# Expert stage: the layernorm-statistics handshake between Vector and GpSimd, and the signal that the down-projection weights are ready for the tensor engine

A Trainium2 kernel in raw Bass, reviewed for correctness before it was run.

## The reference

~~~python
import jax, jax.numpy as jnp
from jax import lax
import numpy as np
D_MODEL = 1024
BATCH = 1
SEQ = 4096
DEPTH = 1
CHUNK = 64
N_META = 16
WINDOW = 128
WIN_CHUNKS = WINDOW // CHUNK
HEAD_DIM = 64
N_Q_HEADS = 8
N_KV_HEADS = 2
Q_PER_KV = N_Q_HEADS // N_KV_HEADS
ATTN_WIDTH = N_Q_HEADS * HEAD_DIM
KV_WIDTH = N_KV_HEADS * HEAD_DIM
CONV_WIDTH = D_MODEL // 2
CONV_K = 3
N_BRANCH = 2
N_GROUPS = 4
EXPERTS_PER_GROUP = 8
N_EXPERTS = N_GROUPS * EXPERTS_PER_GROUP
TOP_K = 2
EXPERT_HIDDEN = D_MODEL // 2
LN_EPS = 1e-5
NEG_INF = -1e30
IN_WIDTHS = (ATTN_WIDTH, KV_WIDTH, KV_WIDTH, CONV_WIDTH, CONV_WIDTH, CONV_WIDTH, N_BRANCH * D_MODEL)
IN_COLS = sum(IN_WIDTHS)
IN_SPLITS = tuple(int(c) for c in np.cumsum(IN_WIDTHS)[:-1])
kernel_name = "hybrid_swa_sink_shortconv_hiermoe_deepnorm"
def _layernorm(x, g, b):
    xf = x.astype(jnp.float32)
    mu = jnp.mean(xf, axis=-1, keepdims=True)
    var = jnp.mean(jnp.square(xf - mu), axis=-1, keepdims=True)
    y = (xf - mu) * lax.rsqrt(var + LN_EPS) * g.astype(jnp.float32) + b.astype(jnp.float32)
    return y.astype(x.dtype)
def _alibi_slopes():
    s = 2.0 ** (-8.0 * (np.arange(N_Q_HEADS) + 1) / N_Q_HEADS)
    return jnp.asarray(s, dtype=jnp.float32).reshape(N_KV_HEADS, Q_PER_KV)
def _alibi_bias(qpos, kpos, valid):
    dist = jnp.abs(qpos[:, :, None] - kpos[:, None, :]).astype(jnp.float32)
    bias = -_alibi_slopes()[:, :, None, None, None] * dist
    return jnp.where(valid[:, None, :], bias, NEG_INF)
def _sink_attend(q, k, v, bias, sinks):
    s = jnp.einsum('bnqkgd,bnskd->bkgnqs', q.astype(jnp.float32), k.astype(jnp.float32))
    s = s * (HEAD_DIM ** -0.5) + bias
    sink = sinks.astype(jnp.float32).reshape(N_KV_HEADS, Q_PER_KV)[None, :, :, None, None, None]
    sink = jnp.broadcast_to(sink, s.shape[:-1] + (1,))
    p = jax.nn.softmax(jnp.concatenate([s, sink], axis=-1), axis=-1)[..., :-1]
    o = jnp.einsum('bkgnqs,bnskd->bnqkgd', p, v.astype(jnp.float32))
    return o.astype(q.dtype)
def _window_attention(q, k, v, sinks):
    B, L, _ = q.shape
    S = L - N_META
    nc = S // CHUNK
    q = q.reshape(B, L, N_KV_HEADS, Q_PER_KV, HEAD_DIM)
    k = k.reshape(B, L, N_KV_HEADS, HEAD_DIM)
    v = v.reshape(B, L, N_KV_HEADS, HEAD_DIM)
    qm, km, vm = q[:, :N_META], k[:, :N_META], v[:, :N_META]
    mpos = jnp.arange(N_META)
    bias_m = _alibi_bias(mpos[None], mpos[None], jnp.ones((1, N_META), dtype=bool))
    o_meta = _sink_attend(qm[:, None], km[:, None], vm[:, None], bias_m, sinks)[:, 0]
    qr = q[:, N_META:].reshape(B, nc, CHUNK, N_KV_HEADS, Q_PER_KV, HEAD_DIM)
    kr = k[:, N_META:].reshape(B, nc, CHUNK, N_KV_HEADS, HEAD_DIM)
    vr = v[:, N_META:].reshape(B, nc, CHUNK, N_KV_HEADS, HEAD_DIM)
    shifts = list(range(WIN_CHUNKS - 1, 0, -1))
    def _band(t, tm):
        pad = ((0, 0), (0, 0), (0, 0), (0, 0), (0, 0))
        parts = [jnp.broadcast_to(tm[:, None], (B, nc, N_META, N_KV_HEADS, HEAD_DIM))]
        for j in shifts:
            parts.append(jnp.pad(t, ((0, 0), (j, 0)) + pad[2:])[:, :nc])
        parts.append(t)
        return jnp.concatenate(parts, axis=2)
    kb, vb = _band(kr, km), _band(vr, vm)
    cidx = jnp.arange(nc)[:, None]
    cpos = N_META + cidx * CHUNK + jnp.arange(CHUNK)[None]
    kpos = jnp.concatenate([jnp.broadcast_to(mpos[None], (nc, N_META))]
                           + [cpos - j * CHUNK for j in shifts] + [cpos], axis=1)
    valid = jnp.concatenate([jnp.ones((nc, N_META), dtype=bool)]
                            + [jnp.broadcast_to(cidx >= j, (nc, CHUNK)) for j in shifts]
                            + [jnp.ones((nc, CHUNK), dtype=bool)], axis=1)
    o_real = _sink_attend(qr, kb, vb, _alibi_bias(cpos, kpos, valid), sinks)
    return jnp.concatenate([o_meta.reshape(B, N_META, ATTN_WIDTH),
                            o_real.reshape(B, S, ATTN_WIDTH)], axis=1)
def _causal_depthwise_conv(u, w):
    return lax.conv_general_dilated(u, w[:, None, :].astype(u.dtype), window_strides=(1,),
                                    padding=[(CONV_K - 1, 0)],
                                    dimension_numbers=('NWC', 'WIO', 'NWC'),
                                    feature_group_count=u.shape[-1])
def _mixer(h, w_in, sinks, conv_w, w_attn_out, w_conv_out, w_o):
    proj = h @ w_in
    q, k, v, cb, cc, ch, gates = jnp.split(proj, IN_SPLITS, axis=-1)
    y_attn = _window_attention(q, k, v, sinks) @ w_attn_out
    y_conv = (cb * _causal_depthwise_conv(cc * ch, conv_w)) @ w_conv_out
    g = jax.nn.sigmoid(gates.astype(jnp.float32)).astype(h.dtype)
    g_attn, g_conv = jnp.split(g, N_BRANCH, axis=-1)
    return (g_attn * y_attn + g_conv * y_conv) @ w_o
def _hier_moe(h, w_rg, b_rg, w_re, b_re, w_gate, w_up, w_down):
    B, L, D = h.shape
    xt = h.reshape(-1, D)
    T = xt.shape[0]
    g_prob = jax.nn.softmax((xt @ w_rg + b_rg).astype(jnp.float32), axis=-1)
    g_top, g_idx = lax.top_k(g_prob, 1)
    e_logits = (xt @ w_re + b_re).astype(jnp.float32).reshape(T, N_GROUPS, EXPERTS_PER_GROUP)
    sel = jnp.broadcast_to(g_idx[:, :, None], (T, 1, EXPERTS_PER_GROUP))
    e_in = jnp.take_along_axis(e_logits, sel, axis=1)[:, 0]
    e_top, e_loc = lax.top_k(e_in, TOP_K)
    weight = g_top * jax.nn.softmax(e_top, axis=-1)
    eid = (g_idx * EXPERTS_PER_GROUP + e_loc).reshape(-1)
    tok = jnp.repeat(jnp.arange(T), TOP_K)
    order = jnp.argsort(eid)
    sizes = jnp.bincount(eid, length=N_EXPERTS).astype(jnp.int32)
    tok_s = tok[order]
    xs = xt[tok_s]
    a = jax.nn.silu(lax.ragged_dot(xs, w_gate, sizes)) * lax.ragged_dot(xs, w_up, sizes)
    ys = lax.ragged_dot(a, w_down, sizes) * weight.reshape(-1)[order][:, None].astype(h.dtype)
    out = jnp.zeros_like(xt).at[tok_s].add(ys)
    return out.reshape(B, L, D)
def setup_inputs(seed: int = 0) -> dict:
    key = jax.random.key(seed)
    ks = jax.random.split(key, 24)
    f32 = jnp.float32
    beta = (8.0 * DEPTH) ** -0.25
    nrm = lambda k, shape, s: jax.random.normal(k, shape, f32) * s
    D = D_MODEL
    col_scale = np.ones((IN_COLS,), np.float32)
    v0 = ATTN_WIDTH + KV_WIDTH
    col_scale[v0:v0 + KV_WIDTH] = beta
    w_in = nrm(ks[2], (DEPTH, D, IN_COLS), D ** -0.5) * jnp.asarray(col_scale)
    return {
        "x": nrm(ks[0], (BATCH, SEQ, D), 1.0),
        "meta_tokens": nrm(ks[1], (N_META, D), 1.0),
        "ln0_g": 1.0 + nrm(ks[3], (D,), 0.02),
        "ln0_b": nrm(ks[4], (D,), 0.02),
        "w_in": w_in,
        "attn_sinks": nrm(ks[5], (DEPTH, N_Q_HEADS), 1.0),
        "conv_w": nrm(ks[6], (DEPTH, CONV_K, CONV_WIDTH), CONV_K ** -0.5),
        "w_attn_out": nrm(ks[7], (DEPTH, ATTN_WIDTH, D), beta * ATTN_WIDTH ** -0.5),
        "w_conv_out": nrm(ks[8], (DEPTH, CONV_WIDTH, D), beta * CONV_WIDTH ** -0.5),
        "w_o": nrm(ks[9], (DEPTH, D, D), beta * D ** -0.5),
        "ln1_g": 1.0 + nrm(ks[10], (DEPTH, D), 0.02),
        "ln1_b": nrm(ks[11], (DEPTH, D), 0.02),
        "w_router_group": nrm(ks[12], (DEPTH, D, N_GROUPS), D ** -0.5),
        "b_router_group": nrm(ks[13], (DEPTH, N_GROUPS), 0.01),
        "w_router_expert": nrm(ks[14], (DEPTH, D, N_EXPERTS), D ** -0.5),
        "b_router_expert": nrm(ks[15], (DEPTH, N_EXPERTS), 0.01),
        "w_exp_gate": nrm(ks[16], (DEPTH, N_EXPERTS, D, EXPERT_HIDDEN), D ** -0.5),
        "w_exp_up": nrm(ks[17], (DEPTH, N_EXPERTS, D, EXPERT_HIDDEN), D ** -0.5),
        "w_exp_down": nrm(ks[18], (DEPTH, N_EXPERTS, EXPERT_HIDDEN, D), beta * EXPERT_HIDDEN ** -0.5),
        "ln2_g": 1.0 + nrm(ks[19], (DEPTH, D), 0.02),
        "ln2_b": nrm(ks[20], (DEPTH, D), 0.02),
    }
def reference(x, meta_tokens, ln0_g, ln0_b, w_in, attn_sinks, conv_w, w_attn_out, w_conv_out,
              w_o, ln1_g, ln1_b, w_router_group, b_router_group, w_router_expert,
              b_router_expert, w_exp_gate, w_exp_up, w_exp_down, ln2_g, ln2_b):
    alpha = (2.0 * DEPTH) ** 0.25
    B = x.shape[0]
    meta = jnp.broadcast_to(meta_tokens[None].astype(x.dtype), (B, N_META, D_MODEL))
    h = _layernorm(jnp.concatenate([meta, x], axis=1), ln0_g, ln0_b)
    for l in range(DEPTH):
        mix = _mixer(h, w_in[l], attn_sinks[l], conv_w[l], w_attn_out[l], w_conv_out[l], w_o[l])
        h = _layernorm(alpha * h + mix, ln1_g[l], ln1_b[l])
        ffn = _hier_moe(h, w_router_group[l], b_router_group[l], w_router_expert[l],
                        b_router_expert[l], w_exp_gate[l], w_exp_up[l], w_exp_down[l])
        h = _layernorm(alpha * h + ffn, ln2_g[l], ln2_b[l])
    return h[:, N_META:]
_drawn_inputs = setup_inputs
def setup_inputs(seed=0):
    import zlib
    import numpy as np
    out = dict(_drawn_inputs(seed))
    spreads = {}
    factors = {'meta_tokens': 64.0,
     'attn_sinks': 33.031,
     'b_router_group': 27.268,
     'b_router_expert': 22.361,
     'ln2_g': 8.065,
     'ln2_b': 8.377,
     'w_attn_out': 4.239}
    for name, (base, spread) in spreads.items():
        noise = np.random.default_rng([zlib.crc32(name.encode()), seed]).standard_normal(out[name].shape)
        drawn = base * np.exp(spread * noise) if base else spread * noise
        out[name] = __import__('jax').numpy.asarray(drawn.astype(out[name].dtype))
    for name, factor in factors.items():
        out[name] = (out[name] * factor).astype(out[name].dtype)
    return out
~~~

## The kernel before

This version failed with a data race:

~~~text
RaceCondition: Single-core race (core 0)
WRITE(e_moments) without proper synchronization with prior op READ(e_moments) which is Pool instruction #380, but this WRITE is only synchronized with Pool instructions through #373.
Prior Instruction I-5753 :  PL TensorScalarPtr out=[dt.float32@e_rstd_set:[[1, 128], [1, 1]]] in=[dt.float32@e_moments_set+1:[[2, 128], [1, 1]], 0.000007071067811865476] op0=AluOpType.add reverse0=False op1=AluOpType.bypass reverse1=False apply_transpose=False is_tensor_scalar_addr=False is_scalar_tensor_tensor=False is_tensor_tensor_scan=False negate_second_output=False  update:S[e_rstd_made]++1
Current Instruction I-6201 : DVE BNStatsAggregate out=[dt.float32@e_moments_set:[[2, 128], [1, 2]]] in=[dt.float32@e_stats_set:[[12, 128], [1, 12]]]  update:S[e_moments_made]++1
~~~

Parts that the change does not touch are left out, as marked.

~~~python
import concourse.bass as bass
from concourse import mybir
from contextlib import ExitStack
import math
FP32 = mybir.dt.float32
F32R = mybir.dt.float32r
I32 = mybir.dt.int32
ALU = mybir.AluOpType
ACT = mybir.ActivationFunctionType
AX = mybir.AxisListType.X
P = 128
ALPHA = 2.0 ** 0.25
LN_EPS = 1e-5
NEG_INF = -1e30
CHUNK = 64
HEAD = 64
HEADS = 8
PAIRS = HEADS // 2
TAPS = 3
TOK = 512
TILES = TOK // P
BOTH = 1024
NOWHERE = 65536.0
def hold(eng, sem, value):
    eng.wait_ge(sem, value)
    eng.nop(nofuse=True)
def layernorm_stats(v, rows, x, stats, moments, ln_step, step0, ln_moments):
    half = x.shape[1] // 2
    v.bn_stats(stats[0:rows, 0, :], x[:, 0:half])
    v.bn_stats(stats[0:rows, 1, :], x[:, half:2 * half]).then_inc(ln_step, 1)
    hold(v, ln_step, step0 + 1)
    v.bn_aggr(moments[0:rows, :], stats[0:rows, :, :]).then_inc(ln_moments, 1)
def rsqrt(po, rows, moments, rstd, minus_half, ln_rstd, count):
# ... lines 34 to 36 left out
def mixer(nc, t, x, w_in, w_attn_out, w_conv_out, w_o, h1, logits):
    D = x.shape[1]
    S = x.shape[0]
    KD = D // P
    BLOCKS = S // TOK
    AW = w_attn_out.shape[0]
    CW = w_conv_out.shape[0]
    KA, KC = AW // P, CW // P
    KVW = 128
    META = t["meta"].shape[0]
    PREV = META + CHUNK
    KEYS = PREV + P
    G, E = t["w_rg"].shape[1], t["w_re"].shape[1]
    L = G + E
# ... lines 51 to 66 left out
    N = len(strips)
    RAW = 5
# ... lines 69 to 72 left out
    UNITS = 2 * TILES
# ... lines 74 to 80 left out
    NOUT = len(outputs)
# ... lines 82 to 98 left out
    with ExitStack() as ctx:
        def sb(name, shape, dt=FP32):
            return ctx.enter_context(nc.sbuf_tensor(name, shape, dt))
        def sem(name):
            return ctx.enter_context(nc.semaphore(name))
# ... lines 104 to 164 left out
        banks = [ctx.enter_context(nc.psum_tensor(f"bank{i}", [P, TOK], FP32)) for i in range(8)]
# ... lines 166 to 168 left out
        with ExitStack() as c1, nc.Block() as block:
            def sem1(name):
                return c1.enter_context(nc.semaphore(name))
# ... lines 172 to 372 left out
        RT_AT = {MIX0 + i: i for i in range(TILES + 1)}
        LGT_AT, LG_AT = MIX0 + TILES + 1, MIX0 + TILES + 2
        X_AT = {MIX0 + 8 + i: i for i in range(TILES)}
        LN0_AT = {MIX0 + 8 + 3 * i: i for i in range(TILES)}
        HX_AT = {WO0 - 1 + i: i for i in range(2 * TILES)}
        LNS = 2 * TILES
# ... lines 379 to 383 left out
        with nc.Block() as block:
            @block.sync
            def _(sp):
                def load(s, b):
                    hold(sp, lo_ready, b * N + s + 1)
                    for dst, src in strip_dmas(*strips[s % N], raw[:, s % RAW, :]):
                        sp.dma_start(dst, src).then_inc(raw_in[s % RAW], 16)
                load(0, 0)
                with sp.Fori(0, BLOCKS) as b:
                    for s in range(N):
                        load(s + 1, b)
                        if s - 3 in LN1_AT:
                            i1 = LN1_AT[s - 3]
                            hold(sp, ln_done, b * LNS + i1 + 1)
                            for at in (0, TOK + S):
                                sp.dma_start(h1[bass.ds(b * TOK + (at + i1 * P), P), :], h[:, i1, :])\
                                  .then_inc(h1_out[i1], 16)
                        if s in X_AT:
                            i1 = X_AT[s]
                            hold(sp, h_copied, b * TILES + i1 + 1)
                            nxt = (b + 1) % BLOCKS
                            sp.dma_start(xs[:, i1, :], x[bass.ds(nxt * TOK + i1 * P, P), :]).then_inc(x_in[i1], 16)
# ... lines 406 to 413 left out
            def _(po):
                def deviation(n, i1):
                    hold(po, ln_moments, n + 1)
                    rsqrt(po, P, moments[:, i1, :], rstd[:, i1, :], minus_half, ln_rstd, 2 * n)
                def scale(n, i1, rows, gain, shift):
# ... lines 419 to 422 left out
                with po.Fori(0, BLOCKS) as b:
# ... lines 424 to 428 left out
                    for i1 in range(TILES):
                        hold(po, h1_out[i1], 32 * b + 32)
                        hold(po, rt_ready, b * 2 * TILES + 2 * i1 + 2)
                        po.tensor_copy(h[:, i1, :], xs[:, i1, :]).then_inc(h_copied, 1)
                    for i1 in range(TILES):
# ... lines 434 to 525 left out
            DVE_STEPS = 3 * UNITS + TILES + 2 * TILES + 4 * KC
            @block.vector
            def _(v):
# ... lines 529 to 542 left out
                def take_logits(b, block_of):
                    v.wait_ge(lg_ready, b + 1)
                    v.tensor_tensor(logits[:, bass.ds(block_of * TILES, TILES), :],
                                    quad[1][:, 0:TILES * L].rearrange("p (t l) -> p t l", l=L),
                                    b_r[:, :].unsqueeze(1).to_broadcast([P, TILES, L]), ALU.add).then_inc(lg_taken, 1)
                v.sem_inc(lo_ready, RAW)
                v.sem_inc(strip_done, 2)
                v.sem_inc(pj_taken[0], 1)
                v.sem_inc(pj_taken[1], 1)
                v.sem_inc(wo_taken, 1)
                v.sem_inc(hx_lo, 1)
                v.wait_ge(hi_ready, 1)
                v.tensor_tensor(w_lo[:, 0, :], raw[:, 0, :], w_hi[:, 0, :].bitcast(FP32), ALU.subtract)\
                 .then_inc(lo_ready, 1)
                with v.Fori(0, BLOCKS) as b:
# ... lines 558 to 578 left out
                    for s, (kind, i) in enumerate(strips):
# ... lines 580 to 655 left out
                        if kind == "cb":
                            got, taken, count = output(s)
                            v.tensor_tensor(work[3][:, 0:TOK], got, work[1][:, 0:TOK], ALU.mult).then_inc(taken, 1)
                            v.wait_ge(taken, count)
                            v.sem_inc(z_ready, 1)
                        if kind == "out":
                            taken_by_act(s - 1)
# ... lines 663 to 716 left out
            def _(pe):
                def product(out, hi, lo, x_hi, x_lo, first, last):
                    pe.matmul(out, hi, x_hi, start=first, stop=False)
                    pe.matmul(out, hi, x_lo, start=False, stop=False)
                    return pe.matmul(out, lo, x_hi, start=False, stop=last)
                def router_rows(b, i):
                    pe.wait_ge(ln_done, b * LNS + i + 1)
# ... lines 724 to 738 left out
                def router_logits(b):
                    hold(pe, lgT_taken, b + 1)
                    for i in range(TILES):
                        mm = pe.transpose(quad[1][:, i * L:(i + 1) * L], logitsT[0:L, i * P:(i + 1) * P],
# ... lines 743 to 873 left out
def route(nc, t, logits, keep):
    NT = logits.shape[1]
    G, E = t["w_rg"].shape[1], t["w_re"].shape[1]
    EG = E // G
    L = G + E
    row_index, slot_weight, bounds, slot_tiles = keep
    MT = slot_tiles
    SECOND = TOK + NT * P
    with ExitStack() as ctx:
        def sb(name, shape, dt=FP32):
            return ctx.enter_context(nc.sbuf_tensor(name, shape, dt))
        def sem(name):
            return ctx.enter_context(nc.semaphore(name))
# ... lines 887 to 905 left out
        earlier = sb("r_earlier", [P, NT, E])
        total = sb("r_total", [P, E])
        tiles_i, tiles_f = sb("r_tiles_i", [P, E], I32), sb("r_tiles_f", [P, E])
        upto, first = sb("r_upto", [P, E]), sb("r_first", [P, E])
# ... lines 910 to 912 left out
        OH = 8
        hot_lo, hot_hi = sb("r_hot_lo", [P, OH, P]), sb("r_hot_hi", [P, OH, MT])
        listed = sb("r_listed", [P, OH, 2, MT])
        ranks = [ctx.enter_context(nc.psum_tensor(f"r_rank{i}", [P, TOK], FP32)) for i in range(2)]
        totals = [ctx.enter_context(nc.psum_tensor(f"r_totals{i}", [P, TOK], FP32)) for i in range(2)]
# ... lines 918 to 928 left out
        with nc.Block() as block:
# ... lines 930 to 969 left out
            def _(v):
# ... lines 971 to 1028 left out
                for q in range(1, NT):
                    link(v.tensor_tensor(earlier[:, q, :], earlier[:, q - 1, :], tot(q - 1), ALU.add))
                link(v.tensor_tensor(total[:, :], earlier[:, NT - 1, :], tot(NT - 1), ALU.add))
                link(v.tensor_scalar(tiles_i[:, :], total[:, :], float(P - 1), None, ALU.add))
                link(v.tensor_scalar(tiles_i[:, :], tiles_i[:, :], P.bit_length() - 1, None, ALU.arith_shift_right))
                link(v.tensor_copy(tiles_f[:, :], tiles_i[:, :]))
# ... lines 1035 to 1038 left out
                v.tensor_copy(bounds[:, 1, :], upto[:, :])
                v.scalar_tensor_tensor(out=bounds[:, 4, :], in0=upto[:, :], scalar=float(BOTH), in1=first[:, :],
                                       op0=ALU.mult, op1=ALU.add)
                v.tensor_scalar(bounds[:, 2, 0:E - 1], upto[:, 0:E - 1], -1.0, None, ALU.add)
# ... lines 1043 to 1062 left out
                for j in range(2 * NT):
                    if j % 3:
                        number_tile(v, j, hi_made_dve)
                    if j >= OH:
                        v.wait_ge(hots_used, j - OH + 1)
                    v.tensor_scalar(hot_lo[:, j % OH, :], count_up[:, :], in_tile[:, j:j + 1], None, ALU.is_equal)\
                     .then_inc(lo_made, 1)
                v.wait_ge(listed_up, 1)
                v.tensor_copy(slot_weight[:, 2:], ranks[0][:, MT:2 * MT])
                link(v.tensor_copy(code[:, :], ranks[0][:, 0:MT]))
                v.tensor_copy(row_index[:, 2:, 1], code[:, :])
                v.tensor_scalar(over_out[:, :], code[:, :], float(SECOND), NOWHERE, ALU.is_lt, ALU.mult)
                v.tensor_scalar(over_part[:, :], code[:, :], float(SECOND), NOWHERE, ALU.is_ge, ALU.mult)
                link(v.tensor_scalar(second[:, :], code[:, :], float(SECOND), float(SECOND), ALU.is_ge, ALU.mult))
                v.tensor_tensor(row_index[:, 2:, 0], code[:, :], second[:, :], ALU.subtract)
                v.scalar_tensor_tensor(out=row_index[:, 2:, 3], in0=code[:, :], scalar=-float(SECOND + TOK),
                                       in1=over_out[:, :], op0=ALU.add, op1=ALU.add)
                link(v.scalar_tensor_tensor(out=over_part[:, :], in0=code[:, :], scalar=float(SECOND),
                                            in1=over_part[:, :], op0=ALU.add, op1=ALU.add))
                link(v.tensor_scalar(code[:, :], code[:, :], 1.0, NOWHERE, ALU.is_lt, ALU.mult))
                v.tensor_tensor(row_index[:, 2:, 2], over_part[:, :], code[:, :], ALU.add)
            @block.tensor
            def _(pe):
                pe.wait_ge(tables, 4)
                pe.wait_ge(both_ready, 1)
                flat = both[:, :, :].rearrange("p t e -> p (t e)")
                for q in range(2):
                    pe.matmul(ranks[q][:, :], before[:, :], flat[:, q * TOK:(q + 1) * TOK], start=True, stop=True)
                    mm = pe.matmul(totals[q][:, :], ones[:, :], flat[:, q * TOK:(q + 1) * TOK], start=True, stop=True)
                mm.then_inc(counted, 1)
                for j in range(2 * NT):
                    pe.wait_ge(lo_made, j + 1)
                    pe.wait_ge(worth_made, j + 1)
                    mm = pe.matmul(ranks[0][:, 0:2 * MT], hot_lo[:, j % OH, :],
                                   listed[:, j % OH, :, :].rearrange("p q t -> p (q t)"),
                                   start=(j == 0), stop=(j == 2 * NT - 1))
                    if j < 2 * NT - 1:
                        mm.then_inc(hots_used, 1)
                mm.then_inc(listed_up, 1)
def experts(nc, t, h1, out, keep):
    S, D = out.shape
    E, _, F = t["w_gate"].shape
    KD, KF = D // P, F // P
    row_index, slot_weight, bounds, MT = keep
    least = 2 * S // P
    GC = KD * F // D
    CH = 3 * GC
    DC = CH - 2 * GC
    KC = KD // GC
    def chunk(e, c):
        if c < 2 * GC:
            w, j = (t["w_gate"], c) if c < GC else (t["w_up"], c - GC)
            return w[bass.ds(e, 1), j * KC * P:(j + 1) * KC * P, :].rearrange("o (k p) n -> p (o k) n", p=P)
        j = c - 2 * GC
        return t["w_down"][bass.ds(e, 1), j * P:(j + 1) * P, :].rearrange("o p n -> p (o n)")
    with ExitStack() as ctx:
        def sb(name, shape, dt=FP32):
            return ctx.enter_context(nc.sbuf_tensor(name, shape, dt))
        def sem(name):
            return ctx.enter_context(nc.semaphore(name))
        raw = sb("e_raw", [P, CH, D])
        w_hi, w_lo = sb("e_w_hi", [P, CH, D], F32R), sb("e_w_lo", [P, CH, D], F32R)
        rows = sb("e_rows", [P, D])
        xT_hi, xT_lo = sb("e_xT_hi", [P, KD, P], F32R), sb("e_xT_lo", [P, KD, P], F32R)
        act = sb("e_act", [P, F])
        prod = sb("e_prod", [P, F])
        aT_hi, aT_lo = sb("e_aT_hi", [P, KF, P], F32R), sb("e_aT_lo", [P, KF, P], F32R)
        base, both, done = sb("e_base", [P, D]), sb("e_both", [P, D]), sb("e_done", [P, D])
        finished = sb("e_finished", [P, D])
        gain, shift = sb("e_gain", [P, D]), sb("e_shift", [P, D])
        stats, moments = sb("e_stats", [P, 2, 6]), sb("e_moments", [P, 2])
        rstd = sb("e_rstd", [P, 1])
        minus_half = sb("e_minus_half", [P, 1])
        x_at, y_at, out_at = sb("e_x_at", [P, 1], I32), sb("e_y_at", [P, 2], I32), sb("e_out_at", [P, 1], I32)
        ident = sb("e_ident", [P, P])
        bank = [ctx.enter_context(nc.psum_tensor(f"e_bank{i}", [P, TOK], FP32)) for i in range(8)]
        gate_p, up_p, aT_p, tp, yp = bank[0], bank[1], bank[2], bank[4:6], bank[6:8]
        raw_in = [sem(f"e_raw_in{c}") for c in range(CH)]
        hi_ready, lo_ready = sem("e_hi_ready"), sem("e_lo_ready")
        down_hi, down_lo = sem("e_down_hi"), sem("e_down_lo")
        gate_ready, up_ready = sem("e_gate_ready"), sem("e_up_ready")
        act_ready, prod_ready = sem("e_act_ready"), sem("e_prod_ready")
        aT_ready, a_hi, a_ready = sem("e_aT_ready"), sem("e_a_hi"), sem("e_a_ready")
        rows_in, x_at_set = sem("e_rows_in"), sem("e_x_at_set")
        y_at_set, out_at_set = sem("e_y_at_set"), sem("e_out_at_set")
        t_ready, t_hi, t_lo = sem("e_t_ready"), sem("e_t_hi"), sem("e_t_lo")
        y_ready, y_taken = sem("e_y_ready"), sem("e_y_taken")
        ident_ready, zeros_ready = sem("e_ident_ready"), sem("e_zeros_ready")
        consts_in = sem("e_consts_in")
        base_in, part_out, rows_out = sem("e_base_in"), sem("e_part_out"), sem("e_rows_out")
        stats_made, moments_made, rstd_made, centred, finish = (
            sem("e_stats_made"), sem("e_moments_made"), sem("e_rstd_made"), sem("e_centred"), sem("e_finish"))
        def tiles_of(eng, e):
            return [eng.value_load(bounds[0:1, q, bass.ds(e, 1)], min_val=0, max_val=top)
                    for q, top in ((0, MT - 1), (1, MT - 1), (2, MT))]
        def count_tiles(eng):
            return eng.value_load(bounds[0:1, 1, E - 1:E], min_val=least, max_val=MT - 2)
        def split_count(e, c, high):
            if c < 2 * GC:
                return (hi_ready if high else lo_ready), e * 2 * GC + c + 1
            return (down_hi if high else down_lo), e * DC + c - 2 * GC + 1 + DC
        with nc.Block() as block:
            @block.sync
            def _(sp):
                def load(e, c):
                    dst = raw[:, c, :]
                    if c < 2 * GC:
                        dst = dst.rearrange("p (k n) -> p k n", k=KC)
                    sp.dma_start(dst, chunk(e, c)).then_inc(raw_in[c], 16)
                for c in range(CH):
                    if c == GC:
                        sp.wait_ge(rows_in, 16)
                    load(0, c)
                for dst, row in ((gain, t["ln2_g"]), (shift, t["ln2_b"])):
                    sp.dma_start(dst[:, :], row.unsqueeze(0).to_broadcast([P, D])).then_inc(consts_in, 16)
                with sp.Fori(0, E - 1) as e:
                    for c in range(CH):
                        hold(sp, *split_count(e, c, False))
                        load(e + 1, c)
            @block.gpsimd
            def _(po):
                po.memset(ident[:, :], 0.0).then_inc(ident_ready, 1)
                po.wait_ge(ident_ready, 1)
                po.affine_select(out=ident[:, :], in_=ident[:, :], compare_op=ALU.not_equal, fill=1.0, base=0,
                                 pattern=[[-1, P]], channel_multiplier=1).then_inc(ident_ready, 1)
                po.memset(minus_half[:, :], -0.5)
                total = count_tiles(po)
                def gather_rows(g):
                    hold(po, t_ready, g * 2)
                    po.tensor_copy(x_at[:, :], row_index[:, bass.ds(g + 2, 1), 0]).then_inc(x_at_set, 1)
                    hold(po, x_at_set, g + 1)
                    po.indirect_dma_start(out=rows[:, :], out_offset=None, in_=h1[0:TOK + S, :],
                                          in_offset=bass.IndirectOffsetOnAxis(ap=x_at[:, 0:1], axis=0))\
                      .then_inc(rows_in, 16)
                    hold(po, rows_in, g * 16 + 16)
                def gather_base(g):
                    po.tensor_copy(y_at[:, :], row_index[:, bass.ds(g + 2, 1), 1:3].rearrange("p o q -> p (o q)"))\
                      .then_inc(y_at_set, 1)
                    hold(po, y_at_set, g + 2)
                    po.indirect_dma_start(out=base[:, :], out_offset=None, in_=h1[:, :],
                                          in_offset=bass.IndirectOffsetOnAxis(ap=y_at[:, 0:1], axis=0))\
                      .then_inc(base_in, 16)
                def store_part(g):
                    hold(po, y_taken, g * 2 + 6)
                    po.indirect_dma_start(out=h1[:, :],
                                          out_offset=bass.IndirectOffsetOnAxis(ap=y_at[:, 1:2], axis=0),
                                          in_=both[:, :], in_offset=None,
                                          bounds_check=h1.shape[0] - 1, oob_is_err=False).then_inc(part_out, 16)
                def deviation(g):
                    hold(po, moments_made, g + 2)
                    po.tensor_scalar(rstd[:, :], moments[:, 1:2], LN_EPS / (ALPHA * ALPHA), None, ALU.add)\
                      .then_inc(rstd_made, 1)
                    hold(po, rstd_made, g * 2 + 5)
                    po.tensor_tensor(rstd[:, :], rstd[:, :], minus_half[:, :], ALU.pow).then_inc(rstd_made, 1)
                def store_rows(g):
                    po.tensor_copy(out_at[:, :], row_index[:, bass.ds(g + 2, 1), 3]).then_inc(out_at_set, 1)
                    hold(po, out_at_set, g + 3)
                    hold(po, finish, g + 3)
                    po.indirect_dma_start(out=out[:, :],
                                          out_offset=bass.IndirectOffsetOnAxis(ap=out_at[:, 0:1], axis=0),
                                          in_=finished[:, :], in_offset=None,
                                          bounds_check=S - 1, oob_is_err=False).then_inc(rows_out, 16)
                gather_rows(0)
                gather_base(-1)
                po.indirect_dma_start(out=finished[:, :], out_offset=None, in_=h1[:, :],
                                      in_offset=bass.IndirectOffsetOnAxis(ap=y_at[:, 0:1], axis=0))\
                  .then_inc(rows_out, 16)
                gather_rows(1)
                with po.Fori(0, total) as g:
                    gather_rows(g + 2)
                    store_rows(g - 2)
                    store_part(g - 1)
                    deviation(g - 1)
                    hold(po, part_out, g * 16 + 16)
                    gather_base(g)
                store_rows(total - 2)
                deviation(total - 1)
                store_rows(total - 1)
                hold(po, rows_out, total * 16 + 48)
            @block.scalar
            def _(a):
                def evacuate(count):
                    for half in range(2):
                        a.wait_ge(t_ready, count + half + 1)
                        a.activation(xT_hi[:, 4 * half:4 * half + 4, :],
                                     tp[half][:, :].rearrange("p (k c) -> p k c", k=4), ACT.Copy).then_inc(t_hi, 1)
                def split_hi(e, c):
                    a.wait_ge(raw_in[c], e * 16 + 16)
                    a.activation(w_hi[:, c, :], raw[:, c, :], ACT.Copy).then_inc(split_count(e, c, True)[0], 1)
                a.sem_inc(down_hi, DC)
                for c in range(2 * GC):
                    if c == GC:
                        evacuate(0)
                    split_hi(0, c)
                with a.Fori(0, E) as e:
                    lo, hi, swap = tiles_of(a, e)
                    with a.Fori(lo, hi) as g:
                        a.wait_ge(gate_ready, g + 1)
                        a.activation(act[:, :], gate_p[:, :], ACT.Silu).then_inc(act_ready, 1)
                        with a.If(g == swap):
                            for c in range(GC):
                                split_hi(e + 1, c)
                        evacuate(g * 2 + 2)
                        with a.If(g == swap):
                            for c in range(GC, 2 * GC):
                                split_hi(e + 1, c)
                        a.wait_ge(aT_ready, g + 1)
                        a.activation(aT_hi[:, :, :], aT_p[:, :].rearrange("p (k c) -> p k c", k=KF), ACT.Copy)\
                         .then_inc(a_hi, 1)
                        with a.If(g == lo):
                            a.wait_ge(y_ready, g * 2 + 2)
                            for c in range(2 * GC, CH):
                                split_hi(e, c)
            @block.vector
            def _(v):
                def evacuate(hi_count):
                    for half in range(2):
                        v.wait_ge(t_hi, hi_count + half + 1)
                        part = slice(4 * half, 4 * half + 4)
                        v.tensor_tensor(xT_lo[:, part, :], tp[half][:, :].rearrange("p (k c) -> p k c", k=4),
                                        xT_hi[:, part, :].bitcast(FP32), ALU.subtract).then_inc(t_lo, 1)
                def split_lo(e, c):
                    v.wait_ge(*split_count(e, c, True))
                    v.tensor_tensor(w_lo[:, c, :], raw[:, c, :], w_hi[:, c, :].bitcast(FP32), ALU.subtract)\
                     .then_inc(split_count(e, c, False)[0], 1)
                def add_base(g):
                    v.wait_ge(base_in, g * 16 + 32)
                    for half in range(2):
                        v.wait_ge(y_ready, g * 2 + 3 + half)
                        part = slice(half * TOK, (half + 1) * TOK)
                        v.scalar_tensor_tensor(out=both[:, part], in0=yp[half][:, :],
                                               scalar=slot_weight[:, bass.ds(g + 2, 1)], in1=base[:, part],
                                               op0=ALU.mult, op1=ALU.add).then_inc(y_taken, 1)
                    for half in range(2):
                        v.wait_ge(y_taken, g * 2 + 5 + half)
                        ins = v.bn_stats(stats[:, half, :], both[:, half * TOK:(half + 1) * TOK])
                    ins.then_inc(stats_made, 1)
                    hold(v, stats_made, g + 2)
                    v.bn_aggr(moments[:, :], stats[:, :, :]).then_inc(moments_made, 1)
                def normalise(g):
                    v.wait_ge(moments_made, g + 3)
                    v.scalar_tensor_tensor(out=done[:, :], in0=both[:, :], scalar=moments[:, 0:1], in1=gain[:, :],
                                           op0=ALU.subtract, op1=ALU.mult).then_inc(centred, 1)
                    v.wait_ge(centred, g + 3)
                    v.wait_ge(rstd_made, g * 2 + 6)
                    v.wait_ge(rows_out, g * 16 + 48)
                    v.scalar_tensor_tensor(out=finished[:, :], in0=done[:, :], scalar=rstd[:, 0:1],
                                           in1=shift[:, :], op0=ALU.mult, op1=ALU.add).then_inc(finish, 1)
                total = count_tiles(v)
                v.memset(aT_hi[:, :, :].bitcast(FP32), 0.0)
                v.memset(aT_lo[:, :, :].bitcast(FP32), 0.0).then_inc(a_ready, 1)
                for c in range(2 * GC, CH):
                    v.memset(w_hi[:, c, :].bitcast(FP32), 0.0)
                    v.memset(w_lo[:, c, :].bitcast(FP32), 0.0).then_inc(down_lo, 1)
                v.memset(both[:, :], 0.0)
                v.memset(moments[:, :], 0.0).then_inc(moments_made, 1)
                v.memset(rstd[:, :], 0.0).then_inc(rstd_made, 2)
                v.sem_inc(y_taken, 2)
                v.wait_ge(consts_in, 32)
                for c in range(2 * GC):
                    if c == GC:
                        evacuate(0)
                    split_lo(0, c)
                with v.Fori(0, E) as e:
                    lo, hi, swap = tiles_of(v, e)
                    with v.Fori(lo, hi) as g:
                        with v.If(g == swap):
                            for c in range(GC):
                                split_lo(e + 1, c)
                        v.wait_ge(act_ready, g + 1)
                        v.wait_ge(up_ready, g + 1)
                        v.tensor_tensor(prod[:, :], up_p[:, :], act[:, :], ALU.mult).then_inc(prod_ready, 1)
                        evacuate(g * 2 + 2)
                        normalise(g - 2)
                        with v.If(g == swap):
                            for c in range(GC, 2 * GC):
                                split_lo(e + 1, c)
                        v.wait_ge(a_hi, g + 1)
                        v.tensor_tensor(aT_lo[:, :, :], aT_p[:, :].rearrange("p (k c) -> p k c", k=KF),
                                        aT_hi[:, :, :].bitcast(FP32), ALU.subtract).then_inc(a_ready, 1)
                        add_base(g - 1)
                        with v.If(g == lo):
                            for c in range(2 * GC, CH):
                                split_lo(e, c)
                normalise(total - 2)
                add_base(total - 1)
                normalise(total - 1)
            @block.tensor
            def _(pe):
                def product(out_p, hi, lo, x_hi, x_lo, first, last):
                    pe.matmul(out_p, hi, x_hi, start=first, stop=False)
                    pe.matmul(out_p, hi, x_lo, start=False, stop=False)
                    return pe.matmul(out_p, lo, x_hi, start=False, stop=last)
                def transposes(rows_count):
                    pe.wait_ge(rows_in, rows_count)
                    for half in range(2):
                        for k in range(4):
                            c = (4 * half + k) * P
                            mm = pe.transpose(tp[half][:, k * P:(k + 1) * P], rows[:, c:c + P], ident[:, :])
                        mm.then_inc(t_ready, 1)
                def down(g, splits):
                    pe.wait_ge(a_ready, g + 2)
                    pe.wait_ge(y_taken, g * 2 + 4)
                    for j in range(KF):
                        pe.wait_ge(down_lo, splits + j + 1)
                        for half in range(2):
                            w = slice(half * TOK, (half + 1) * TOK)
                            mm = product(yp[half][:, :], aT_hi[:, j, :], aT_lo[:, j, :],
                                         w_hi[:, 2 * GC + j, w], w_lo[:, 2 * GC + j, w], j == 0, j == KF - 1)
                            if j == KF - 1:
                                mm.then_inc(y_ready, 1)
                total = count_tiles(pe)
                pe.wait_ge(ident_ready, 2)
                transposes(16)
                with pe.Fori(0, E) as e:
                    span = pe.value_load(bounds[0:1, 4, bass.ds(e, 1)], min_val=1, max_val=BOTH * MT - 1)
                    lo, hi = span % BOTH, span // BOTH
                    with pe.Fori(lo, hi) as g:
                        pe.wait_ge(t_lo, g * 2 + 2)
                        for out_p, c0, ready in ((gate_p, 0, gate_ready), (up_p, GC, up_ready)):
                            for k in range(KD):
                                c = c0 + k // KC
                                w = slice((k % KC) * F, (k % KC + 1) * F)
                                if k % KC == 0:
                                    pe.wait_ge(*split_count(e, c, False))
                                mm = product(out_p[:, 0:F], xT_hi[:, k, :], xT_lo[:, k, :], w_hi[:, c, w],
                                             w_lo[:, c, w], k == 0, k == KD - 1)
                            mm.then_inc(ready, 1)
                        transposes(g * 16 + 32)
                        down(g - 1, (e + (g - lo + BOTH - 1) // BOTH) * DC)
                        pe.wait_ge(prod_ready, g + 1)
                        for j in range(KF):
                            mm = pe.transpose(aT_p[:, j * P:(j + 1) * P], prod[:, j * P:(j + 1) * P], ident[:, :])
                        mm.then_inc(aT_ready, 1)
                down(total - 1, E * DC)
def encoder_block(nc, x, meta_tokens, ln0_g, ln0_b, w_in, attn_sinks, conv_w, w_attn_out, w_conv_out, w_o,
                  ln1_g, ln1_b, w_router_group, b_router_group, w_router_expert, b_router_expert,
                  w_exp_gate, w_exp_up, w_exp_down, ln2_g, ln2_b, out):
    x2, out2 = x[0], out[0]
    S, D = x2.shape
    E = w_router_expert.shape[2]
    NT = S // P
    slot_tiles = 2 * NT + E + 1
    slot_tiles += slot_tiles % 2
    t = dict(meta=meta_tokens, ln0_g=ln0_g, ln0_b=ln0_b, ln1_g=ln1_g[0], ln1_b=ln1_b[0], ln2_g=ln2_g[0],
             ln2_b=ln2_b[0], sinks=attn_sinks[0], conv_w=conv_w[0], w_rg=w_router_group[0],
             b_rg=b_router_group[0], w_re=w_router_expert[0], b_re=b_router_expert[0],
             w_gate=w_exp_gate[0], w_up=w_exp_up[0], w_down=w_exp_down[0])
    h1 = nc.dram_tensor("h1_rows", [2 * (TOK + S), D], FP32).ap()
    with ExitStack() as ctx:
        def sb(name, shape, dt=FP32):
            return ctx.enter_context(nc.sbuf_tensor(name, shape, dt))
        logits = sb("logits", [P, NT, w_router_group.shape[2] + E])
        mixer(nc, t, x2, w_in[0], w_attn_out[0], w_conv_out[0], w_o[0], h1, logits)
        keep = (sb("row_index", [P, slot_tiles + 2, 4], I32), sb("slot_weight", [P, slot_tiles + 2]),
                sb("bounds", [P, 5, E], I32), slot_tiles)
        route(nc, t, logits, keep)
        experts(nc, t, h1, out2, keep)
_INS = ["x", "meta_tokens", "ln0_g", "ln0_b", "w_in", "attn_sinks", "conv_w", "w_attn_out", "w_conv_out", "w_o",
        "ln1_g", "ln1_b", "w_router_group", "b_router_group", "w_router_expert", "b_router_expert",
        "w_exp_gate", "w_exp_up", "w_exp_down", "ln2_g", "ln2_b"]
def kernel(**inputs):
    import numpy as _np
    import concourse.bacc as _bacc
    from concourse import mybir as _mybir
    from concourse.bass_utils import run_bass_kernel_spmd as _run
    nc = _bacc.Bacc("TRN2", target_bir_lowering=False, num_devices=1)
    arrays, args = {}, []
    for name in _INS:
        a = _np.ascontiguousarray(inputs[name])
        arrays[f"in_{name}_dram"] = a
        args.append(nc.dram_tensor(f"in_{name}_dram", a.shape, _mybir.dt.from_np(a.dtype), kind="ExternalInput").ap())
    shape = arrays["in_x_dram"].shape
    args.append(nc.dram_tensor("out_0_dram", shape, _mybir.dt.float32, kind="ExternalOutput").ap())
    encoder_block(nc, *args)
    r = _run(nc, [arrays], core_ids=[0])
    return r.results[0]["out_0_dram"]
~~~

## The change

The expert loop is a software pipeline. For each tile, Vector adds the weighted expert output to its base row and takes mean and variance, GpSimd turns the variance into a reciprocal deviation, and Vector normalises one trip later. The change makes GpSimd wait for the statistics of the tile it is about to process. It also replaces the tensor engine's per-chunk waits on `down_lo`, whose targets needed register division, with one per-tile counter, `down_set`, that Vector raises once the current expert's down weights are split.

~~~diff
--- before.py
+++ after.py
@@ -1138,9 +1138,9 @@
         bank = [ctx.enter_context(nc.psum_tensor(f"e_bank{i}", [P, TOK], FP32)) for i in range(8)]
         gate_p, up_p, aT_p, tp, yp = bank[0], bank[1], bank[2], bank[4:6], bank[6:8]
         raw_in = [sem(f"e_raw_in{c}") for c in range(CH)]
         hi_ready, lo_ready = sem("e_hi_ready"), sem("e_lo_ready")
-        down_hi, down_lo = sem("e_down_hi"), sem("e_down_lo")
+        down_hi, down_lo, down_set = sem("e_down_hi"), sem("e_down_lo"), sem("e_down_set")
         gate_ready, up_ready = sem("e_gate_ready"), sem("e_up_ready")
         act_ready, prod_ready = sem("e_act_ready"), sem("e_prod_ready")
         aT_ready, a_hi, a_ready = sem("e_aT_ready"), sem("e_a_hi"), sem("e_a_ready")
         rows_in, x_at_set = sem("e_rows_in"), sem("e_x_at_set")
@@ -1208,9 +1208,9 @@
                                           out_offset=bass.IndirectOffsetOnAxis(ap=y_at[:, 1:2], axis=0),
                                           in_=both[:, :], in_offset=None,
                                           bounds_check=h1.shape[0] - 1, oob_is_err=False).then_inc(part_out, 16)
                 def deviation(g):
-                    hold(po, moments_made, g + 2)
+                    hold(po, moments_made, g + 3)
                     po.tensor_scalar(rstd[:, :], moments[:, 1:2], LN_EPS / (ALPHA * ALPHA), None, ALU.add)\
                       .then_inc(rstd_made, 1)
                     hold(po, rstd_made, g * 2 + 5)
                     po.tensor_tensor(rstd[:, :], rstd[:, :], minus_half[:, :], ALU.pow).then_inc(rstd_made, 1)
@@ -1317,8 +1317,10 @@
                 v.memset(both[:, :], 0.0)
                 v.memset(moments[:, :], 0.0).then_inc(moments_made, 1)
                 v.memset(rstd[:, :], 0.0).then_inc(rstd_made, 2)
                 v.sem_inc(y_taken, 2)
+                v.wait_ge(down_lo, DC)
+                v.sem_inc(down_set, 1)
                 v.wait_ge(consts_in, 32)
                 for c in range(2 * GC):
                     if c == GC:
                         evacuate(0)
@@ -1343,8 +1345,10 @@
                         add_base(g - 1)
                         with v.If(g == lo):
                             for c in range(2 * GC, CH):
                                 split_lo(e, c)
+                        v.wait_ge(down_lo, e * DC + 2 * DC)
+                        v.sem_inc(down_set, 1)
                 normalise(total - 2)
                 add_base(total - 1)
                 normalise(total - 1)
             @block.tensor
@@ -1359,13 +1363,13 @@
                         for k in range(4):
                             c = (4 * half + k) * P
                             mm = pe.transpose(tp[half][:, k * P:(k + 1) * P], rows[:, c:c + P], ident[:, :])
                         mm.then_inc(t_ready, 1)
-                def down(g, splits):
+                def down(g):
                     pe.wait_ge(a_ready, g + 2)
+                    pe.wait_ge(down_set, g + 2)
                     pe.wait_ge(y_taken, g * 2 + 4)
                     for j in range(KF):
-                        pe.wait_ge(down_lo, splits + j + 1)
                         for half in range(2):
                             w = slice(half * TOK, (half + 1) * TOK)
                             mm = product(yp[half][:, :], aT_hi[:, j, :], aT_lo[:, j, :],
                                          w_hi[:, 2 * GC + j, w], w_lo[:, 2 * GC + j, w], j == 0, j == KF - 1)
@@ -1388,14 +1392,14 @@
                                 mm = product(out_p[:, 0:F], xT_hi[:, k, :], xT_lo[:, k, :], w_hi[:, c, w],
                                              w_lo[:, c, w], k == 0, k == KD - 1)
                             mm.then_inc(ready, 1)
                         transposes(g * 16 + 32)
-                        down(g - 1, (e + (g - lo + BOTH - 1) // BOTH) * DC)
+                        down(g - 1)
                         pe.wait_ge(prod_ready, g + 1)
                         for j in range(KF):
                             mm = pe.transpose(aT_p[:, j * P:(j + 1) * P], prod[:, j * P:(j + 1) * P], ident[:, :])
                         mm.then_inc(aT_ready, 1)
-                down(total - 1, E * DC)
+                down(total - 1)
 def encoder_block(nc, x, meta_tokens, ln0_g, ln0_b, w_in, attn_sinks, conv_w, w_attn_out, w_conv_out, w_o,
                   ln1_g, ln1_b, w_router_group, b_router_group, w_router_expert, b_router_expert,
                   w_exp_gate, w_exp_up, w_exp_down, ln2_g, ln2_b, out):
     x2, out2 = x[0], out[0]
~~~

## The check

The check is the build for the chip, then a run in the instruction-level simulator with its race detector on. The run must end, and the outputs must be finite and agree with the reference within bounds. The ways it can end:

A. it passes
B. a data race: two accesses to the same memory (SBUF, PSUM or DRAM) that nothing orders, a PSUM bank conflict among them
C. a semaphore race: a wait that different increments can meet, or an increment or clear that is not ordered with a wait and can change what the wait sees
D. deadlock or hang: instructions wait on each other for ever, whether the build finds the cycle, the simulator stops, or the run times out
E. NaN or inf turns up in an output or on the way
F. wrong values: finite, but they differ from the reference by more than the check allows
G. a read of memory that was never written or still holds another tile's data, or an access out of bounds
H. the build refuses the kernel: no space, an operand or instruction that the hardware rules do not allow, or a check of the builder such as low-precision accumulation
I. the chip stops the program with an error

## The review, before the run

**Moments, the reported race.** `moments_made` starts at 1 from the memset, and `add_base(n)` runs from n = -1, so it stands at n+3 after tile n. The old `g + 2` was one short. The new `hold(po, moments_made, g + 3)` equals the target `normalise(g)` already uses.

The opposite direction also holds. `rstd_made` starts at 2 and gains 2 per deviation, so it is 2n+6 after tile n. `normalise(g-2)` waits for 2g+2, which means `deviation(g-2)` has finished, before `add_base(g-1)` rewrites `moments`. The tail keeps this order.

**rstd.** `deviation(g-1)` writes it after `store_rows(g-2)` held `finish` at g+1, so the last reader is done. The inner hold of 2g+5 is 2 + 2(g+1) + 1, which is exact.

**Deadlock from the later hold.** Pool trip g now needs `add_base(g-1)`, in Vector trip g.
- That needs `base_in` 16g+16, issued in Pool trip g-1.
- It needs `y_ready` 2g+2, from `down(g-1)` in PE trip g.
- PE trip g needs `rows_in` 16g+32, issued in Pool trip g-1 (before the loop when g = 0).
- `normalise(g-2)` needs `rows_out` 16g+16 and `rstd_made` 2g+2, both from Pool trip g-1 or from setup.

No edge returns to the same Pool trip.

**down_set.** It is 1 after the memsets and g+2 after Vector trip g. `down(g-1)` waits for g+1, the end of Vector trip g-1. That trip waited for `down_lo` at `e * DC + 2 * DC`, the full split of the expert owning tile g-1. On an expert's first trip the split precedes the wait; on later trips the wait is already met. `down(-1)` needs 1 and `down(total-1)` needs total+1; both are reached.

A sequencer increment alone does not prove that an engine instruction completed (the Trainium skill, "PSUM — Partial Sum Buffer"). Here `v.wait_ge(down_lo, ...)` comes directly before `v.sem_inc(down_set, 1)`, so completion is observed first. The ACT writes to `w_hi` are covered because `split_lo` waits on `down_hi`. Only Vector increments `down_set`.

**Overwriting down weights.** ACT waits for `y_ready` 2g+2 before the new `split_hi`, and Vector waits for `down_hi`. The previous expert's last `down` is therefore complete.

**Other buffers, found safe.**
- `both`: `store_part` completes (`part_out`) before `gather_base`, whose `base_in` gates the next write.
- `y_at`: the `part_out` hold and the `y_taken` chain cover both index columns.
- `finished`: `normalise` waits on `rows_out` before writing.
- `h1`: each `store_part` lies between completed gathers.
- `yp`, `tp`, `gate_p`, `up_p`, `aT_p`: `y_taken`, `t_lo` and `prod_ready` order reuse. ACT and Vector read each `tp` half in turn.
- Shared DMA semaphores: successive users of `rows_out`, `base_in` and `part_out` do not overlap.

**Least trusted place: `out_at`.** `store_rows` runs `po.tensor_copy(out_at...)` before `hold(po, finish, g + 3)`. At that point Pool has no semaphore proof that the previous row scatter, which took its indices from `out_at`, is complete. The proof arrives only with `finish`, through `rows_out`.

Scatter descriptors are generated on GpSimd (the Trainium skill, "DMA: Bandwidth & Descriptors"). If the index read belongs to the Pool instruction, Pool order covers it, through the `rstd_made` hold that `deviation` puts between two calls of `store_rows`. If the detector charges it to the outstanding DMA, this is a write-after-read race on the second trip. The earlier failure probably came on the first trip, so it gives no clearance here.

**Values and build.** The epsilon is scaled by 1/ALPHA² to match a base of h + ffn/ALPHA. Warm-up tiles use zeroed `aT`, weights, `both`, `moments` and `rstd`, so they stay finite provided the omitted lines initialise the first two slots. The final tile needs no `store_part`, because the highest expert is always a token's second. Shapes and SBUF use are unchanged; one semaphore is added.

Chances: A 66%, B 18%, C 3%, D 3%, E 1%, F 6%, G 1%, H 1%, I 1%.

Forecast: A.

## The result

The version failed with a data race.

~~~text
RaceCondition: Single-core race (core 0)
WRITE(e_out_at) without proper synchronization with prior op READ(e_out_at) that updates e_rows_out to 1344, but this WRITE only waited on e_rows_out >= 1328.
Prior Instruction I-5798 :  PL DMACopy out=[dt.float32@out_0_dram_set:[[1024, 4096], [1, 1024]]] in=[dt.float32@e_finished_set:[[1024, 128], [1, 1024]], dt.int32@e_out_at_set:[[1, 128], [1, 1]], R[Pool_val_4095_5796]] queue=qPoolDynamic mode=Copy oob_is_err=False cce_op=AluOpType.bypass single_packet=False ant_dge_precooked=False  update:S[e_rows_out]+=16
Current Instruction I-5813 :  PL TensorCopy out=[dt.int32@e_out_at_set:[[1, 128], [1, 1]]] in=[dt.int32@row_index_set:R[Pool_tmp_5820][[400, 128], [4, 1]]]  update:S[e_out_at_set]++1
~~~

## The repair

A later version passed the same check. Against the failing version:

~~~diff
--- before.py
+++ after.py
@@ -1209,21 +1209,21 @@
                                           in_=both[:, :], in_offset=None,
                                           bounds_check=h1.shape[0] - 1, oob_is_err=False).then_inc(part_out, 16)
                 def deviation(g):
                     hold(po, moments_made, g + 3)
                     po.tensor_scalar(rstd[:, :], moments[:, 1:2], LN_EPS / (ALPHA * ALPHA), None, ALU.add)\
                       .then_inc(rstd_made, 1)
                     hold(po, rstd_made, g * 2 + 5)
                     po.tensor_tensor(rstd[:, :], rstd[:, :], minus_half[:, :], ALU.pow).then_inc(rstd_made, 1)
                 def store_rows(g):
+                    hold(po, finish, g + 3)
                     po.tensor_copy(out_at[:, :], row_index[:, bass.ds(g + 2, 1), 3]).then_inc(out_at_set, 1)
                     hold(po, out_at_set, g + 3)
-                    hold(po, finish, g + 3)
                     po.indirect_dma_start(out=out[:, :],
                                           out_offset=bass.IndirectOffsetOnAxis(ap=out_at[:, 0:1], axis=0),
                                           in_=finished[:, :], in_offset=None,
                                           bounds_check=S - 1, oob_is_err=False).then_inc(rows_out, 16)
                 gather_rows(0)
                 gather_base(-1)
                 po.indirect_dma_start(out=finished[:, :], out_offset=None, in_=h1[:, :],
                                       in_offset=bass.IndirectOffsetOnAxis(ap=y_at[:, 0:1], axis=0))\
                   .then_inc(rows_out, 16)
~~~

## Why

**The fault.** Three lines of `store_rows` stand in the wrong order:

- `po.tensor_copy(out_at[:, :], row_index[:, bass.ds(g + 2, 1), 3])`
- `hold(po, out_at_set, g + 3)`
- `hold(po, finish, g + 3)`

There is one `out_at` tile, and the scatter that follows reads its row indices from it. In the tail, the next call rewrites `out_at` before Pool has any proof that the previous scatter is complete. That proof is `finish`, and it is awaited one step too late. `out_at_set` shows only that the new copy has landed.

**The arithmetic.** `rows_out` gets 16 from the first gather into `finished`, then 16 from each `store_rows`, starting at n = -2. After `store_rows(n)` it stands at 16n + 64.

- The prior read brings it to 1344, so n = 80.
- The racing write is the copy in `store_rows(81)`.
- Pool's last `finish` wait was 83, in `store_rows(80)`. That value comes from `normalise(80)`, which waited for `rows_out` at 16·80 + 48 = 1328. This is the number in the message, and it covers only `store_rows(79)`.
- `deviation(81)` in between waits for `add_base(81)`. In the tail Vector runs that after `normalise(80)`, so it proves no more than 1328.

**Where it happened.** Within one `store_rows`, the copy is traced before the DMA. Here the copy, I-5813, has the higher number, so it belongs to a later call in the text. In the earlier run I-5753 was a tensor_scalar of `deviation`. If Pool numbering is the same in both versions, which the diff suggests, I-5753 lies in the loop. The pair is then `store_rows(total - 2)` and `store_rows(total - 1)`, with total = 82. That fits `least` = 64 and `MT - 2` = 96.

**Why not earlier.** The copy had run in every trip without a report, although the `finish` wait is as late there. Inside the loop, Pool waits after each scatter for DMAs that it issued later: `hold(po, part_out, g * 16 + 16)` and the `rows_in` hold in `gather_rows`. In the tail only `deviation` lies between the two scatters. That the detector credits such a wait with the older DMA's reads on the same queue is an inference; no message says so.

**The repair.** `hold(po, finish, g + 3)` moves above the copy. For g = 81 it waits for 84, which `normalise(81)` raises after waiting for `rows_out` ≥ 16·81 + 48 = 1344. The old scatter is then complete before its index tile is rewritten. This is real ordering, so the repair cures the fault and does not just silence the check.

It adds no cycle. The same wait already stood before the scatter, and `normalise` needs nothing from `out_at`. The repaired version passed. The only lines that differ are the removed and re-inserted `hold`.

**What the change did.** `store_rows` is untouched by it, so the defect was already in the version before, whose run stopped at the `e_moments` race. The new target in `deviation` removed that stop. The `down_set` lines have nothing to do with this message.

**Not settled.** The evidence does not show how the detector treats older DMAs of one queue. It also does not show whether waiting directly on `rows_out` before the copy would pass as well (not run).

## On a chip

Harm is not shown: it would need row indices of one tile to be replaced while its scatter is still being prepared, and Pool's `rstd_made` hold in `deviation(total - 1)` stands between the two. The Trainium skill ("GPSIMD Engine Reference") says consecutive Pool instructions are no barrier between the Q7 cores and that a pair of cores generates the descriptors. No page says when the indices are read, and the Vector work that `deviation` waits for may make the overlap less likely.

## The review in hindsight

The review named the cause and chose A. It called `out_at` the least trusted place and stated the missing order exactly: "The proof arrives only with `finish`, through `rows_out`." It then left the matter at "If the index read belongs to the Pool instruction, Pool order covers it", and gave that unproved case most of the weight.

The code leaned the other way. Before `y_at` is rewritten in the loop there is `hold(po, part_out, g * 16 + 16)`, and each rewrite of `x_at` comes after a `rows_in` hold. Both index tiles wait for the completion of a DMA that reads them; `out_at` alone does not.

"on the second trip" was also off: the report came at `store_rows(81)`. The review did not separate the loop, where later DMAs are awaited between two scatters, from the tail, where `store_rows(total - 2)` and `store_rows(total - 1)` have only `deviation` between them. "The earlier failure probably came on the first trip" fits the code: the memset alone meets the old target of `deviation(-1)`.

Its checks of `moments`, `rstd` and `down_set` agree with the later pass.

## What to carry to other kernels

The index tile of an indirect DMA is an operand of that DMA: before rewriting it, wait for something that proves the DMA complete, even when both are issued from GpSimd. A wait that already exists may simply stand on the wrong side of the rewrite. Walk the loop's tail separately, since waits that stand between two uses of a buffer inside the loop may be absent between the tail's calls. When one race is repaired, check the lines the change leaves alone, because the earlier failure may have stopped the run before reaching them.
